# A change to a kernel

A Trainium2 kernel in raw Bass. Each change is traced through the code before it is run; then its result is given, and at the end why.

## The inputs

From the reference program:

~~~python
D_MODEL = 1024
BATCH = 1
SEQ = 1024
DEPTH = 1
DEC_BATCH = 8
DEC_SEQ = 4
PAST_LEN = 1024
PAGE_SIZE = 128
D_MIX = D_MODEL
M_HEADS = 4
M_HEAD_DIM = D_MIX // 2 // M_HEADS
D_M = M_HEADS * M_HEAD_DIM
M_CHUNK = 64
CONV_W = 4
N_HEADS = 8
N_HEAD_DIM = (D_MIX - D_M) // N_HEADS
D_N = N_HEADS * N_HEAD_DIM
KV_HEADS = 2
GQA = N_HEADS // KV_HEADS
D_CMP = 16
L_CMP = 2 * D_CMP
L_SEL = 64
TOP_N = 16
WINDOW = 512
Q_BLOCK = 128
SEL_RATIO = L_SEL // D_CMP
SLC_W = tuple([1.0] + [2.0] * (SEL_RATIO - 1) + [1.0])
ROT_DIM = N_HEAD_DIM // 4
ROPE_THETA = 500000.0
NORM_EPS = 1e-6
NEG = -1e30
FORCE = 1e4
KV_W = 2 * KV_HEADS * N_HEAD_DIM
SPLITS = (D_M, D_M, D_M, D_M, D_M, M_HEADS, M_HEADS, D_N, KV_W, KV_W, KV_W, 3 * N_HEADS, D_N)
D_IN = sum(SPLITS)
kernel_name = 'hymba_mlstm_nsa_decode_step'
_drawn_inputs = setup_inputs
def setup_inputs(seed: int = 0) -> dict:
    key = jax.random.key(seed)
    ks = jax.random.split(key, 24)
    f32 = jnp.float32
    n_pages = PAST_LEN // PAGE_SIZE
    n_used = DEC_BATCH * n_pages
    n_pool = n_used + max(n_used // 4, 1)
    win_buf = min(WINDOW, PAST_LEN)
    kvw = (2, KV_HEADS, N_HEAD_DIM)
    def nrm(k, shape, s=1.0):
        return s * jax.random.normal(k, shape, f32)
    page_table = jax.random.permutation(ks[9], n_pool)[:n_used].reshape(DEC_BATCH, n_pages).astype(jnp.int32)
    return {
        'x_prompt': nrm(ks[0], (BATCH, SEQ, D_MODEL)),
        'x_sample': nrm(ks[1], (DEC_BATCH, DEC_SEQ, D_MODEL)),
        'cache_kv_cmp': nrm(ks[2], (DEPTH, n_pool, PAGE_SIZE) + kvw),
        'cache_kv_sel': nrm(ks[3], (DEPTH, n_pool, PAGE_SIZE) + kvw),
        'cache_kv_win': nrm(ks[4], (DEPTH, DEC_BATCH, win_buf) + kvw),
        'state_conv': nrm(ks[5], (DEPTH, DEC_BATCH, CONV_W - 1, 2 * D_M)),
        'state_C': nrm(ks[6], (DEPTH, DEC_BATCH, M_HEADS, M_HEAD_DIM, M_HEAD_DIM), 0.05),
        'state_n': nrm(ks[7], (DEPTH, DEC_BATCH, M_HEADS, M_HEAD_DIM), 0.2),
        'state_m': nrm(ks[8], (DEPTH, DEC_BATCH, M_HEADS)),
        'page_table': page_table,
        'g_pre': 1.0 + nrm(ks[10], (DEPTH, D_MODEL), 0.05),
        'w_in': nrm(ks[11], (DEPTH, D_MODEL, D_IN), D_MODEL ** -0.5),
        'b_igate': nrm(ks[12], (DEPTH, M_HEADS), 0.1),
        'b_fgate': jnp.linspace(3.0, 6.0, M_HEADS, dtype=f32)[None, :] + nrm(ks[13], (DEPTH, M_HEADS), 0.1),
        'w_conv': nrm(ks[14], (DEPTH, CONV_W, 2 * D_M), CONV_W ** -0.5),
        'b_conv': nrm(ks[15], (DEPTH, 2 * D_M), 0.02),
        'w_cmp': nrm(ks[16], (DEPTH, 2, L_CMP, N_HEAD_DIM, N_HEAD_DIM), (L_CMP * N_HEAD_DIM) ** -0.5),
        'pe_cmp': nrm(ks[17], (DEPTH, 2, L_CMP, N_HEAD_DIM), 0.5),
        'w_out': nrm(ks[18], (DEPTH, D_MIX, D_MODEL), D_MIX ** -0.5),
        'g_post': 1.0 + nrm(ks[19], (DEPTH, D_MODEL), 0.05),
    }
def setup_inputs(seed=0):
    import zlib
    import numpy as np
    out = dict(_drawn_inputs(seed))
    spreads = {}
    factors = {}
    for name, (base, spread) in spreads.items():
        noise = np.random.default_rng([zlib.crc32(name.encode()), seed]).standard_normal(out[name].shape)
        drawn = base * np.exp(spread * noise) if base else spread * noise
        out[name] = jnp.asarray(drawn.astype(out[name].dtype))
    for name, factor in factors.items():
        out[name] = (out[name] * factor).astype(out[name].dtype)
    return out
~~~

## The kernel

This version passes the check below. Parts that the changes do not touch are left out, as marked.

~~~python
import math
from contextlib import ExitStack
import numpy as np
import concourse.bass as bass
from concourse import mybir
F32 = mybir.dt.float32
BF16 = mybir.dt.bfloat16
I32 = mybir.dt.int32
ALU = mybir.AluOpType
ACT = mybir.ActivationFunctionType
AX = mybir.AxisListType
P = 128
D = 1024
KC = D // P
T = 1024
NT = T // P
SB, ST = 8, 4
NS = SB * ST
TA = T + NS
MH, MD = 4, 128
DM = MH * MD
NH, ND, KVH = 8, 64, 2
GQ = NH // KVH
DN = NH * ND
KV = 2 * KVH * ND
CONV = 4
DCMP, LCMP = 16, 32
NCMP = T // DCMP
# ... lines 29 to 39 left out
C_Q, C_K, C_V, C_O, C_Z = 0, DM, 2 * DM, 3 * DM, 4 * DM
C_I = 5 * DM
# ... lines 42 to 45 left out
C_KVW = C_KVS + KV
C_G = C_KVW + KV
C_ZN = C_G + 3 * NH
D_IN = C_ZN + DN
GROUPS = [("q_m", C_Q, DM), ("k_m", C_K, DM), ("v_m", C_V, DM), ("o_m", C_O, DM), ("z_m", C_Z, DM),
          ("q_n", C_QN, DN), ("kv_cs", C_KVC, 2 * KV), ("kv_w", C_KVW, KV), ("z_n", C_ZN, DN)]
NG = len(GROUPS)
# ... lines 53 to 59 stand in the diff
K_OLD = K_CAUSAL + P
K_CMP = K_OLD + P
K_MT = K_CMP + NT * NCMP
K_ROPE = K_MT + P
K_END = K_ROPE + (NT + 1) * 2 * HALF
# ... lines 65 to 79 left out
def constant_tables():
# ... lines 81 to 115 left out
    for a in range(3):
        for h in range(MH):
            s[32 * a + h, S_HM + h] = 1
# ... lines 119 to 131 stand in the diff
        return "act"
    return "dve" if name in ("v_m", "z_m", "z_n") else "act"
# ... lines 134 to 140 stand in the diff
def build(nc, I, O):
    ctx = ExitStack()
    with ctx:
        ctx.enter_context(nc.allow_non_contiguous_dma(reason="small parameter rows"))
        sb = lambda name, shape, dt=F32: ctx.enter_context(nc.sbuf_tensor(name, shape, dt))
        sem = lambda name: ctx.enter_context(nc.semaphore(name))
        cst = sb("cst", [P, K_END])
        ident = cst[:, K_ID:K_ID + P]
        masks = sb("masks", [P, K_MT], BF16)
# ... lines 150 to 155 left out
        XT = sb("XT", [P, KC * TA])
        WR = sb("WR", [P, 2 * KC * 512])
# ... lines 158 to 160 left out
        VV = sb("VV", [P, NT * MH * (MD + 1)])
# ... lines 162 to 164 left out
        STG = sb("STG", [P, 2 * KV + 2 * 512])
        MT = sb("MT", [P, 5136])
        PS = ctx.enter_context(nc.psum_tensor("PS", [P, 8 * 512], F32))
        def bank(b, n=1):
            return PS[:, b * 512:(b + n) * 512]
        xt = XT[:, :].rearrange("p (k t) -> p k t", k=KC)
# ... lines 171 to 177 left out
        wr = WR[:, :].rearrange("p (s x) -> p s x", s=2)
        stage_kv = STG[:, 0:2 * KV].rearrange("p (s x) -> p s x", s=2)
        stage_s = STG[:, 2 * KV:2 * KV + 2 * P].rearrange("p (s x) -> p s x", s=2)
        xa = [(KT, QT)[i // 4][:, i % 4 * D:(i % 4 + 1) * D] for i in range(NT)] + [KVN[:, 0:D]]
        xsq = KVN[:, 3 * D:4 * D]
        raw = QN[:, 0:2 * (T + 3)].rearrange("p (s x) -> p s x", s=2)
# ... lines 184 to 190 stand in the diff
        rb = MT[:, 0:T].rearrange("p (a h t) -> p a h t", a=2, h=MH)
# ... lines 192 to 198 stand in the diff
        def cols(n):
            nonlocal o
# ... lines 201 to 204 left out
        par_rows = cols(P)
# ... lines 206 to 212 left out
        gates = cols(NT * 24).rearrange("p (i c) -> p i c", i=NT)
# ... lines 214 to 325 left out
        cxs = [VV[:, n * 2048:n * 2048 + 2048].rearrange("p (c h s n) -> p c h s n", c=2, h=KVH, s=8) for n in range(2)]
        kc_all = [XT[:, 3968 + n * P:3968 + (n + 1) * P] for n in range(SB)]
        vc_all = [XT[:, 4992:5120]] + [XT[:, 7960 + n * P:7960 + (n + 1) * P] for n in range(3)] \
            + [MT[:, 4608 + n * P:4608 + (n + 1) * P] for n in range(4)]
# ... lines 330 to 342 stand in the diff
        act_step = sem("act_step")
# ... lines 344 to 350 stand in the diff
        evac_dve = sem("evac_dve")
        stored_s = [sem(f"stored_s{n}") for n in range(2)]
# ... lines 353 to 484 left out
        OUT_ORDER = [(0, h, c) for h in range(2) for c in range(6)] + [(0, h, c) for h in range(2) for c in (6, 7)] \
# ... lines 486 to 513 left out
        def _(sp):
            xf = I["x_prompt"].rearrange("b t d -> (b t) d")
            xs = I["x_sample"].rearrange("b t d -> (b t) d")
            def load_x(i):
                if i < NT:
                    sp.dma_start(xa[i], xf[i * P:(i + 1) * P, :]).then_inc(x_in[i], 16)
                else:
                    sp.dma_start(xa[i][0:NS, :], xs).then_inc(x_in[i], 16)
            w = I["w_in"].rearrange("l (k p) c -> p (l k) c", p=P)
            def load_w(g):
                name, c0, width = GROUPS[g]
                if g >= 2:
                    sp.wait_ge(proj_done, first_tile(g - 1))
                if name in ("q_n", "z_n"):
                    dst = wr[:, g % 2, :].rearrange("p (k g h d) -> p k g h d", k=KC, g=GQ, h=KVH)
                    src = w[:, :, c0:c0 + width].rearrange("p k (h g d) -> p k h g d", h=KVH, g=GQ)
                    for k in range(KC):
                        for h in range(KVH):
                            sp.dma_start(dst[:, k, :, h, :], src[:, k, h, :, :]).then_inc(w_in_s[g % 2], 16)
                    return
                for q in range(4):
# ... lines 535 to 557 stand in the diff
            def store_mlstm():
                sp.wait_ge(gates_in, 3)
# ... lines 560 to 568 left out
            for g in range(NG):
                if g == 8:
# ... lines 571 to 573 left out
                    sp.dma_start(pe_rows, I["pe_cmp"].rearrange("l c (s r) d -> (l c s) (r d)", r=2)).then_inc(pe_in, 16)
                    sp.dma_start(conv_rows, I["state_conv"].rearrange("l b w c -> (l b w) c")).then_inc(pe_in, 16)
# ... lines 576 to 579 left out
                if g == 6:
                    for i in range(NT):
                        sp.wait_ge(evac_act, evacuated(first_tile(g) + i, "act"))
# ... lines 583 to 625 left out
            def load_wo(c):
                for h in range(KVH):
                    r = DM + (h * GQ + c - 4) * ND
                    sp.dma_start(wo[h * ND:(h + 1) * ND, c, :], I["w_out"][0, r:r + ND, :]).then_inc(wo_late, 16)
# ... lines 630 to 632 left out
            sp.wait_ge(rest_in, 2 * 16)
            sp.wait_ge(proj_done, ALL)
# ... lines 635 to 645 left out
            for a, b in ((0, P), (3 * 512, 8 * 512 + KV)):
                sp.dma_start(MT[0:NS, a:b].rearrange("t (k c) -> t k c", c=P), by_token[:, a // P:b // P, :]).then_inc(us_in, 16)
            for r in range(1, 2):
                sp.dma_start(MT[r * NS:(r + 1) * NS, 3 * 512:4 * 512].rearrange("t (k c) -> t k c", c=P), by_token[:, 12:16, :]).then_inc(st_in, 16)
            sp.dma_start(sct, I["sample_consts"]).then_inc(sct_in, 16)
            sp.dma_start(m0[0:MH, :], I["state_m"].rearrange("l b h -> h (l b)")).then_inc(st_in, 16)
            sp.dma_start(n_rows[0:NS, :], I["state_n"].rearrange("l b h k -> (l b h) k")).then_inc(st_in, 16)
            sp.dma_start(n_new[0:SB, :], I["state_n"].rearrange("l b h k -> (l b) (h k)")).then_inc(st_in, 16)
            for h in range(MH):
                sp.dma_start(c_all[h], I["state_C"][:, :, h, :, :].rearrange("l b v k -> v (l b) k")).then_inc(c_in[h], 16)
# ... lines 656 to 660 left out
            for name, k, c0 in (("s_kv_cmp", 7, 0), ("s_kv_sel", 7, KV)):
                sp.dma_start(O[name].rearrange("l b t x h d -> (l b t) (x h d)"), us[:, k, c0:c0 + KV]).then_inc(s_outs, 16)
# ... lines 663 to 666 left out
            for b in range(SB):
                sp.dma_start(O["s_conv"][0, b, :, :], MT[b * ST + 1:(b + 1) * ST, 512:1536]).then_inc(s_outs, 16)
# ... lines 669 to 681 left out
            sp.dma_start(gpost, I["g_post"].partition_broadcast(P)).then_inc(gp_in, 16)
# ... lines 683 to 693 left out
            for j in range(4):
                r, c = slice(j * NS, (j + 1) * NS), slice(j * 256, (j + 1) * 256)
                sp.dma_start(gpost_s[r, :], I["g_post"][:, c].partition_broadcast(NS)).then_inc(gp_in, 16)
# ... lines 697 to 718 left out
        def _(pool):
            steps = [0]
            def link(ins):
                steps[0] += 1
                ins.then_inc(pool_step, 1)
# ... lines 724 to 740 stand in the diff
            def rotate(x, trig, heads, tmp, rows=P):
                c = trig[0:rows, 0:HALF].unsqueeze(1).unsqueeze(1).broadcast_to([rows, heads, 2, HALF])
# ... lines 743 to 750 left out
            for g in (6, 7):
                for i in range(NT):
                    pool.wait_ge(evac_act, evacuated(first_tile(g) + i, "act"))
# ... lines 754 to 766 left out
            for i in range(NT):
                pool.wait_ge(q_turned, i + 1)
                if i:
                    pool.wait_ge(proj_done, ALL)
                    pool.wait_ge(q_rot, i)
                x = qn[:, i, :].rearrange("p (h x) -> p h x", h=NH)[:, :, 0:2 * HALF].rearrange("p h (a d) -> p h a d", a=2)
                rotate(x, trig[:, i, :], NH, rq if i else rq0).then_inc(q_rot, 1)
# ... lines 774 to 777 left out
                nc.gpsimd.tensor_tensor(p8, p8, s8.unsqueeze(2).broadcast_to([P, NH, NCMP]), ALU.mult).then_inc(pc_scaled, 1)
# ... lines 779 to 799 left out
            xq = us[:, 6, :].rearrange("p (h x) -> p h x", h=NH)[:, :, 0:2 * HALF].rearrange("p h (a d) -> p h a d", a=2)
            rotate(xq, strig, NH, rq, NS).then_inc(s_rot, 1)
            for k, c0 in ((7, KV), (8, 0)):
                pool.wait_ge(s_rot, 1 if k == 7 else 2)
                xk = us[:, k, c0:c0 + P].rearrange("p (h x) -> p h x", h=KVH)[:, :, 0:2 * HALF]
                rotate(xk.rearrange("p h (a d) -> p h a d", a=2), strig, KVH, rtmp, NS).then_inc(s_rot, 1)
# ... lines 806 to 812 stand in the diff
            def link(ins):
                steps[0] += 1
                ins.then_inc(act_step, 1)
                act.wait_ge(act_step, steps[0])
            pr = par_rows
            act.dma_start(pr[0:8, :], I["g_pre"].rearrange("l (k p) -> (l k) p", p=P)).then_inc(params_in, 16)
            act.dma_start(pr[8:40, :], I["w_conv"].rearrange("l j (k p) -> (l j k) p", p=P)).then_inc(params_in, 16)
            act.dma_start(pr[40:48, :], I["b_conv"].rearrange("l (k p) -> (l k) p", p=P)).then_inc(params_in, 16)
            act.dma_start(bias_i[0:MH, :], I["b_igate"].rearrange("l h -> h l")).then_inc(params_in, 16)
            act.dma_start(bias_f[0:MH, :], I["b_fgate"].rearrange("l h -> h l")).then_inc(params_in, 16)
            act.wait_ge(zeros_ready, 1)
# ... lines 824 to 830 stand in the diff
                                     scale=1.0 / D, bias=eps_col[0:rows, :]).then_inc(ss_ready, 1)
            def evac_sample(n, k):
                act.wait_ge(proj_done, n + 1)
                m = SLOTS.index(k)
                if m >= 2:
                    act.wait_ge(stored_s[m % 2], m // 2 * 16)
                r = sample_rows(k)
# ... lines 838 to 874 stand in the diff
            def load_rows(c):
                if c:
# ... lines 877 to 881 left out
            def conv_tanh(u):
                act.wait_ge(conv_done, u + 1)
                dst = (qt if u < 4 else kt)[:, u % 4, :]
                nc.scalar.activation(dst, acc[:, u % 2, :], ACT.Tanh).then_inc(tanh_done, 1)
# ... lines 886 to 892 stand in the diff
                    conv_tanh(u - 1)
            conv_tanh(7)
            evac_sample(first_tile(2) + NT, 3)
            load_rows(0)
            act.wait_ge(gcols_ready, 3)
            for i in range(NT):
                n = first_tile(3) + i
                act.wait_ge(proj_done, n + 1)
                nc.scalar.activation(GM[:, i * DM:(i + 1) * DM], bank(4 + n % 4), ACT.Tanh, scale=0.5)\
                    .then_inc(evac_act, 1)
            evac_sample(first_tile(3) + NT, 4)
            for i in range(NT):
                n = first_tile(4) + i
                act.wait_ge(proj_done, n + 1)
                if i >= 2:
                    act.wait_ge(gated, i - 1)
                nc.scalar.activation(ztmp[:, i % 2, :], bank(4 + n % 4), ACT.Tanh, scale=0.5).then_inc(ztanh, 1)
            evac_sample(first_tile(4) + NT, 5)
            act.wait_ge(qk_ready, 8)
            act.wait_ge(x_turned, NT + 1)
            for n in range(first_tile(5), first_tile(8)):
# ... lines 914 to 917 left out
                else:
                    act.wait_ge(proj_done, n + 1)
                    if g == 5:
                        nc.scalar.activation(qn[:, i, :], b, ACT.Copy, scale=ND ** -0.5).then_inc(evac_act, 1)
                    elif g == 6:
# ... lines 923 to 925 left out
                        nc.scalar.activation(kvn[:, i, 0:KV], b[:, KV:2 * KV], ACT.Copy).then_inc(evac_act, 1)
                    else:
                        nc.scalar.activation(kvn[:, i, KV:2 * KV], b[:, 0:KV], ACT.Copy).then_inc(evac_act, 1)
# ... lines 929 to 953 left out
            def aux_act(i, part):
                if part == 0:
                    act.wait_ge(q_turned, i + 1)
                    nc.scalar.activation(qraw_of(i), bank(aux_bank(i, part)), ACT.Copy).then_inc(qraw_ready, 1)
# ... lines 958 to 964 left out
                else:
# ... lines 966 to 968 left out
                    nc.scalar.activation(ptc, bank(7), ACT.Copy).then_inc(ptc_ready, 1)
            act.wait_ge(h_ready, NT)
            for r in range(TILES[8]):
                n = first_tile(8) + r
                act.wait_ge(proj_done, n + 1)
# ... lines 974 to 992 left out
            nc.scalar.activation(ctmp_s, accs, ACT.Tanh).then_inc(s_tanh_done, 1)
# ... lines 994 to 1031 left out
            nc.scalar.activation(gsig[0:NS, :], us[:, 0, MROW_G:MROW_G + 24], ACT.Tanh, scale=0.5).then_inc(f_act, 1)
            act.wait_ge(qk_rows_turned, 1)
            nc.scalar.activation(us[:, 1, :], bank(2)[0:NS, :], ACT.Copy)
            nc.scalar.activation(us[:, 2, :], bank(3)[0:NS, :], ACT.Copy).then_inc(qk_rows_ready, 1)
# ... lines 1036 to 1061 left out
            nc.scalar.activation(kn_t, bank(3)[:, 384:384 + 2 * NS], ACT.Copy).then_inc(f_act, 1)
# ... lines 1063 to 1067 left out
            def load_wo(c):
                if c < 4:
                    act.dma_start(wo[:, c, :], I["w_out"][0, c * P:(c + 1) * P, :]).then_inc(wo_in, 16)
                else:
                    for h in range(KVH):
                        r = DM + (h * GQ + c - 4) * ND
                        act.dma_start(wo[h * ND:(h + 1) * ND, c, :], I["w_out"][0, r:r + ND, :]).then_inc(wo_in, 16)
            for h in range(MH):
                for half in range(2):
                    act.wait_ge(c_turned, 2 * h + half + 1)
                    if h >= 2 and half == 0:
                        act.wait_ge(num_done, h - 1)
                    nc.scalar.activation(cts[h % 2][:, 4 * half:4 * half + 4, :],
                                         bank(2 + half).rearrange("p (b k) -> p b k", b=4), ACT.Copy).then_inc(ct_ready, 1)
# ... lines 1082 to 1092 left out
            def square(n):
                i, half = divmod(n, 2)
# ... lines 1095 to 1107 left out
            def store(i):
# ... lines 1109 to 1111 left out
                if i + 2 < NT:
                    act.dma_start(xr[:, i % 2, :], I["x_prompt"][0, (i + 2) * P:(i + 3) * P, :]).then_inc(xr_in[i % 2], 16)
# ... lines 1114 to 1127 left out
            nc.scalar.activation(yrs_s, bank(1)[:, 0:1], ACT.Sqrt, scale=1.0 / D, bias=eps_col).then_inc(ys_act, 1)
# ... lines 1129 to 1133 left out
        def _(dve):
            steps = [0]
            def link(ins):
                steps[0] += 1
# ... lines 1138 to 1149 stand in the diff
                    ins = nc.vector.tensor_tensor(xt[:, 4 * half:4 * half + 4, i * P:i * P + rows], b, g, ALU.mult)
                ins.then_inc(xt_ready, 1)
            for i in range(NT + 1):
# ... lines 1153 to 1157 left out
                if i == 1:
                    take_parameters()
                if i:
# ... lines 1161 to 1172 stand in the diff
            link(nc.vector.scalar_tensor_tensor(fl, fp, 0.0, fl, op0=ALU.min, op1=ALU.subtract))
            nc.vector.tensor_tensor_scan(gm_m, fl, ig, 0.0, ALU.add, ALU.max).then_inc(gates_in, 1)
            link(nc.vector.tensor_tensor_scan(gb, gmask, fl, 0.0, ALU.mult, ALU.add))
            dve.wait_ge(gates_in, 2)
            link(nc.vector.tensor_tensor(ga, ig, gb, ALU.subtract))
# ... lines 1178 to 1186 left out
            link(nc.vector.tensor_tensor(by_chunk(ge), by_chunk(ga), wkc[0:MH, :].unsqueeze(2).broadcast_to([MH, NT, P]),
                                         ALU.add))
# ... lines 1189 to 1197 stand in the diff
                for j in range(3):
                    ins = nc.vector.scalar_tensor_tensor(a, r[:, j:j + T], w_par[:, j, u:u + 1], a,
# ... lines 1200 to 1208 left out
            def gate_columns():
                for half in range(2):
                    dve.wait_ge(gcols_turned, half + 1)
                    src = bank(half).rearrange("p (c a x) -> p c a x", c=4, a=4)[:, :, 0:3, 0:MH]
# ... lines 1213 to 1219 stand in the diff
                if u:
                    silu(u - 1)
# ... lines 1222 to 1225 left out
            for i in range(NT):
                n = first_tile(2) + i
                dve.wait_ge(proj_done, n + 1)
                nc.vector.tensor_copy(vv[:, i, :, 0:MD], bank(4 + n % 4).rearrange("p (h d) -> p h d", h=MH))\
                    .then_inc(evac_dve, 1)
            for i in range(NT):
# ... lines 1232 to 1235 left out
                dve.wait_ge(evac_dve, evacuated(n, "dve"))
# ... lines 1237 to 1378 left out
            dve.wait_ge(proj_done, ALL)
# ... lines 1380 to 1385 left out
            def scale(p, h):
# ... lines 1387 to 1530 left out
            def scale_rows(n):
                i, half = divmod(n, 2)
# ... lines 1533 to 1541 left out
                tt(yr[:, i % 2, c], bank(2 + 3 * half), gpost[:, c], ALU.mult).then_inc(y_tmp, 1)
# ... lines 1543 to 1557 left out
            for g in range(2):
# ... lines 1559 to 1567 left out
                dve.wait_ge(g_pe, GPE(g, "gates"))
# ... lines 1569 to 1656 left out
            rows_until(2 * NT)
            finish_rows(NT - 1)
# ... lines 1659 to 1675 stand in the diff
                    pe.wait_ge(xt_ready, i - 1)
                for k in range(KC):
# ... lines 1678 to 1698 stand in the diff
                for c in range(NT):
                    ins = nc.tensor.transpose(bank(c // 4)[:, c % 4 * P:(c % 4 + 1) * P], g4[:, c * P:(c + 1) * P], ident)
                    if c % 4 == 3:
                        ins.then_inc(gcols_turned, 1)
# ... lines 1703 to 1710 stand in the diff
                hs = lambda h: slice(h * P, (h + 1) * P)
                if stage == 0:
# ... lines 1713 to 1723 left out
                elif stage == 1:
                    pe.wait_ge(m1_used, c + 1)
                    if c == 0:
                        pe.wait_ge(zeros_ready, ZEROS + 1)
# ... lines 1728 to 1776 left out
            def turn_values(q):
# ... lines 1778 to 1780 left out
                nc.tensor.transpose(bank(1)[:, P:2 * P], vct_bd, ident).then_inc(vc_turned, 1)
            idb = masks[:, K_ID:K_ID + P]
            def aux(i, part):
                if part == 0:
                    if i:
                        pe.wait_ge(ptc_ready, i)
                    for g in range(GQ):
                        ins = nc.tensor.transpose(bank(aux_bank(i, part))[:, g * P:(g + 1) * P], qn[:, i, g * P:(g + 1) * P], ident)
# ... lines 1789 to 1795 stand in the diff
                        mask = masks[:, K_CMP + i * NCMP:K_CMP + (i + 1) * NCMP].unsqueeze(1).broadcast_to([P, KVH, NCMP])
                        ins = mm(b.rearrange("p (h n) -> p h n", h=KVH), idb, mask, start=False, stop=True)
                    ins.then_inc(sc_done, 1)
                elif part == 2:
# ... lines 1800 to 1802 left out
                    for g in range(GQ):
                        ins = nc.tensor.transpose(bank(aux_bank(i, part))[:, g * P:(g + 1) * P], qn[:, i, g * P:(g + 1) * P], ident)
                    ins.then_inc(qr_turned, 1)
                else:
                    pe.wait_ge(pc_scaled, i + 1)
                    pe.wait_ge(qz_ready, i + 1)
                    for g in range(GQ):
# ... lines 1810 to 1816 stand in the diff
                if g == 8:
                    pe.wait_ge(c_ready, NT)
                    for h in range(MH):
                        nc.tensor.transpose(bank(1)[:, h * P:(h + 1) * P], ct[:, NT % 2, h, 0:MD], ident)
                    nc.tensor.transpose(bank(2)[0:MH, 0:P], ct[:, NT % 2, :, MD], ident)
                    nc.tensor.transpose(bank(2)[0:24, P:2 * P], pconv, ident).then_inc(fin_turned, 1)
# ... lines 1823 to 1839 stand in the diff
                        if r == 2:
                            pe.wait_ge(pe_in, 2 * 16)
                            pe.wait_ge(hm_ready, NT)
                            for k in range(8):
                                nc.tensor.transpose(bank(0)[:, P + 24 * k:P + 24 * k + 24], conv_rows[:, k * P:(k + 1) * P],
                                                    ident[0:24, 0:24])
                            nc.tensor.transpose(bank(0)[:, 0:32], pe_rows, ident[0:32, 0:32]).then_inc(pe_turned, 1)
# ... lines 1847 to 1920 left out
            pe.wait_ge(evac_act, evacuated(ALL - 1, "act"))
            pe.wait_ge(evac_dve, evacuated(ALL - 1, "dve"))
            aux(0, 3)
            for p in range(NT * PAIRS):
# ... lines 1925 to 1928 left out
                if p % PAIRS == 2:
# ... lines 1930 to 1932 left out
                    mm(bank(6), vc_bd, ptc, start=True, stop=False, skip_group_check=True).then_inc(oc_done, 1)
# ... lines 1934 to 2000 left out
            mm(bank(3)[0:SB, :], s_col(S_BMASK, SB)[0:NS, :], kis[0:NS, :], start=True, stop=True).then_inc(f_pe, 1)
# ... lines 2002 to 2030 left out
            mm(bank(7)[:, 0:P], ones_c.to_broadcast([P, P]), prods, start=False, stop=True).then_inc(f_pe, 1)
# ... lines 2032 to 2039 left out
            def fill(n):
                for m in range(filled[0], filled[0] + n):
                    i, half, c = OUT_ORDER[m]
# ... lines 2043 to 2150 left out
            mm(bank(1)[:, 0:1], s_col(S_SAME, P), yss_s, start=True, stop=True).then_inc(ys_pe, 1)
# ... lines 2152 to 2166 left out
    arrays, ins, outs = {}, {}, {}
# ... lines 2168 to 2170 left out
        ins[name] = nc.dram_tensor(f"in_{name}", a.shape, mybir.dt.from_np(a.dtype), kind="ExternalInput").ap()
    for name, a in zip(("consts", "sample_consts"), tables):
        arrays[f"in_{name}"] = a
        ins[name] = nc.dram_tensor(f"in_{name}", a.shape, F32, kind="ExternalInput").ap()
# ... lines 2175 to 2179 left out
~~~

## The check

Each version is built for the chip and then run in the instruction-level simulator with its race detector on. The run must end, and the outputs must be finite and agree with the reference within bounds. A version can fail by a data race, a semaphore race, a deadlock, NaN or inf, wrong values, a read of memory that it has not written, or a refusal by the build. The simulator fills memory that was never written with NaN and refuses most reads of bytes that still belong to an earlier tile.

## Change 1, to the kernel above

~~~diff
--- before.py
+++ after.py
@@ -53,7 +53,6 @@
 BY_COLUMNS = ("q_m", "k_m", "z_n")
 THIRD = TA // 3
 TILES = [DM // P * 3 if name in BY_COLUMNS else NT + 1 for name, _, _ in GROUPS]
-MISC = 3
 MROW_I, MROW_F, MROW_G = 0, 32, 64
 K_ID = 0
 K_CAUSAL = K_ID + P
@@ -119,13 +118,11 @@
             s[32 * a + h, S_RS + a] = 1
     return c, s
 def first_tile(g):
-    return MISC + sum(TILES[:g])
+    return sum(TILES[:g])
 def tile_of(n):
     g = max(g for g in range(NG) if first_tile(g) <= n)
     return g, n - first_tile(g)
 def evac_engine(n):
-    if n < MISC:
-        return "act"
     g, r = tile_of(n)
     name = GROUPS[g][0]
     if name not in BY_COLUMNS and r == NT:
@@ -134,7 +131,9 @@
 def evacuated(n, engine):
     return sum(evac_engine(m) == engine for m in range(n + 1))
 def weights_in(g):
-    return 16 * sum(2 * KC if GROUPS[m][0] in ("q_n", "z_n") else 4 for m in range(g % 2, g + 1, 2))
+    return 16 * sum(2 * KC if GROUPS[m][0] in ("q_n", "z_n") else 4 if m else 3 for m in range(g % 2, g + 1, 2))
+def column_tile(u, third):
+    return 2 * third + u if u < 2 else 3 * u + third
 def sample_rows(k):
     return NS if k == 0 else NS * (GROUPS[k - 1][2] // P)
 SLOTS = [0] + [g + 1 for g in range(NG) if GROUPS[g][0] not in BY_COLUMNS]
@@ -184,7 +183,7 @@
         acc = QN[:, 2 * (T + 3):2 * (T + 3) + 2 * T].rearrange("p (s x) -> p s x", s=2)
         ig, fp, ge, fl = (VV[0:MH, n * T:(n + 1) * T] for n in range(4))
         gm_m, gb, ga, gt = (GM[0:MH, n * T:(n + 1) * T] for n in range(4))
-        gt_rows = VV[MROW_G:MROW_G + 3 * NH, 0:T]
+        raw_rows, gt_rows = VV[0:2 * MH, 0:T], VV[32:64, 0:T]
         ztmp = KTR[:, 0:1024].rearrange("p (s x) -> p s x", s=2)
         rw = MT[:, 0:T]
         o = T
@@ -192,7 +191,7 @@
         rm, dmat, qi, ki, wt, an = (MT[:, o + n * 512:o + (n + 1) * 512] for n in range(6))
         o += 6 * 512
         ct = MT[:, o:o + 2 * MH * (MD + 1)].rearrange("p (s h d) -> p s h d", s=2, h=MH)
-        wmisc = MT[:, T:T + KC * P].rearrange("p (k c) -> p k c", k=KC)
+        wmisc = MT[:, T:T + KC * 32].rearrange("p (k c) -> p k c", k=KC)
         g4 = MT[:, T + 1024:T + 2048]
         gmask = MT[0:MH, T + 2048:T + 3072]
         o = 0
@@ -330,13 +329,13 @@
         ktb = VV[:, 0:2048].rearrange("p (s x) -> p s x", s=4)
         ps_ = [VV[:, 2048:2048 + PAST + NS], VV[:, 3104:3104 + WIN + NS]]
         pts = [STG[:, 0:9 * P].rearrange("p (k x) -> p k x", k=9), pts_win.rearrange("p (k x) -> p k x", k=5)]
-        consts_in = sem("consts_in")
+        w_first = sem("w_first")
         rest_in = sem("rest_in")
         params_in = sem("params_in")
         wmisc_in = sem("wmisc_in")
         x_in = [sem(f"x_in{n}") for n in range(NT + 1)]
         w_in_s = [sem(f"w_in{n}") for n in range(2)]
-        masks_ready = sem("masks_ready")
+        gate_done = sem("gate_done")
         zeros_ready = sem("zeros_ready")
         pool_step = sem("pool_step")
         dve_step = sem("dve_step")
@@ -344,7 +343,7 @@
         ss_ready = sem("ss_ready")
         x_scaled = sem("x_scaled")
         x_turned = sem("x_turned")
-        par_turned = sem("par_turned")
+        gate_rows = sem("gate_rows")
         xt_ready = sem("xt_ready")
         proj_done = sem("proj_done")
         evac_act = sem("evac_act")
@@ -535,23 +534,29 @@
                     sp.dma_start(wr[:, g % 2, q * 2 * width:(q + 1) * 2 * width].rearrange("p (k c) -> p k c", k=2),
                                  w[:, 2 * q:2 * q + 2, c0:c0 + width]).then_inc(w_in_s[g % 2], 16)
             load_x(0)
-            sp.dma_start(ident, I["consts"][:, K_ID:K_ID + P]).then_inc(consts_in, 16)
+            sp.dma_start(ident, I["consts"][:, K_ID:K_ID + P]).then_inc(x_in[0], 16)
             load_x(1)
             load_x(2)
-            sp.wait_ge(zeros_ready, 3)
-            for row, c0, width in ((MROW_I, C_I, 2 * MH), (MROW_G, C_G, 3 * NH)):
-                sp.dma_start(wmisc[:, :, row:row + width], w[:, :, c0:c0 + width]).then_inc(wmisc_in, 16)
+            w0 = wr[:, 0, :].rearrange("p (k c) -> p k c", k=KC)
+            sp.dma_start(w0[:, :, 0:P], w[:, :, 0:P]).then_inc(w_first, 16)
             for i in range(3, NT + 1):
                 load_x(i)
+            for u in range(1, 4):
+                sp.dma_start(w0[:, :, u * P:(u + 1) * P], w[:, :, u * P:(u + 1) * P]).then_inc(w_in_s[0], 16)
+            for row, c0, width in ((0, C_I, 2 * MH), (2 * MH, C_G, 3 * NH)):
+                sp.dma_start(wmisc[:, :, row:row + width], w[:, :, c0:c0 + width]).then_inc(wmisc_in, 16)
             sp.dma_start(cst[:, K_CAUSAL:K_END], I["consts"][:, K_CAUSAL:K_END]).then_inc(rest_in, 16)
             sp.dma_start(table[:, :].rearrange("o (b n) -> o b n", b=SB), I["page_table"].rearrange("(o b) n -> o b n", o=1)).then_inc(rest_in, 16)
-            load_w(0)
             load_w(1)
+            sp.wait_ge(gate_rows, 1)
+            sp.dma_start(fp, raw_rows[MH:2 * MH, :]).then_inc(rest_in, 16)
             def store_sample(k):
-                n = 2 if k == 0 else first_tile(k - 1) + NT
                 r = sample_rows(k)
                 m = SLOTS.index(k) % 2
-                sp.wait_ge(evac_act, evacuated(n, "act"))
+                if k == 0:
+                    sp.wait_ge(gate_rows, 2)
+                else:
+                    sp.wait_ge(evac_act, evacuated(first_tile(k - 1) + NT, "act"))
                 sp.dma_start(US[k, 0:r, :], stage_s[0:r, m, :]).then_inc(stored_s[m], 16)
             sp.dma_start(O["s_kv_win"][0, :, 0:WIN - ST, :, :, :].rearrange("b t x h d -> b (t x h d)"),
                          I["cache_kv_win"][0, :, ST:WIN, :, :, :].rearrange("b t x h d -> b (t x h d)")).then_inc(win_copied, 16)
@@ -724,17 +729,15 @@
                 pool.wait_ge(pool_step, steps[0])
             nc.gpsimd.memset(eps_col, EPS).then_inc(zeros_ready, 1)
             nc.gpsimd.memset(lns_col, LNS).then_inc(zeros_ready, 1)
-            nc.gpsimd.memset(wmisc, 0.0).then_inc(zeros_ready, 1)
+            nc.gpsimd.memset(stage_s[0:NS, 0, :], 0.0).then_inc(zeros_ready, 1)
             nc.gpsimd.memset(g4, 0.0).then_inc(zeros_ready, 1)
             nc.gpsimd.memset(dec_rows, 0.0).then_inc(zeros_ready, 1)
             nc.gpsimd.memset(raw[:, :, 0:3], 0.0).then_inc(zeros_ready, 1)
             link(nc.gpsimd.memset(gmask, 1.0))
             nc.gpsimd.memset(gmask.rearrange("p (c t) -> p c t", t=P)[:, :, 0:1], 0.0).then_inc(zeros_ready, 1)
-            pool.wait_ge(wmisc_in, 2 * 16)
-            nc.gpsimd.tensor_copy(wmisc[:, :, MROW_F:MROW_F + MH], wmisc[:, :, MROW_I + MH:MROW_I + 2 * MH]).then_inc(zeros_ready, 1)
             pool.wait_ge(gcols_ready, 3)
             nc.gpsimd.memset(vv[:, :, :, MD:MD + 1], 1.0).then_inc(zeros_ready, 1)
-            pool.wait_ge(masks_ready, 1)
+            pool.wait_ge(xt_ready, NT + 2)
             nc.gpsimd.memset(ones_c, 1.0)
             nc.gpsimd.memset(kc_bd, 0.0)
             nc.gpsimd.memset(vct_bd, 0.0).then_inc(blocks_zeroed, 1)
@@ -806,7 +809,7 @@
             pool.wait_ge(s_rot, 3)
             for b in range(3, SB):
                 sort_sample(b)
-        ZEROS = 8
+        ZEROS = 7
         @block.scalar
         def _(act):
             steps = [0]
@@ -824,7 +827,7 @@
             link(nc.scalar.activation(xsq[:, 0:1], eps_col, ACT.Sqrt))
             for i in range(NT + 1):
                 rows = P if i < NT else NS
-                act.wait_ge(x_in[i], 16)
+                act.wait_ge(x_in[i], 16 if i else 2 * 16)
                 link(nc.scalar.activation(xsq[0:rows, :], xa[i][0:rows, :], ACT.Square,
                                           accum_out=ssum[0:rows, i:i + 1]))
                 nc.scalar.activation(rstd[0:rows, i:i + 1], ssum[0:rows, i:i + 1], ACT.Sqrt,
@@ -838,37 +841,43 @@
                 nc.scalar.activation(stage_s[0:r, m % 2, :], bank(4 + n % 4)[0:r, 0:P], ACT.Copy)\
                     .then_inc(evac_act, 1)
             act.wait_ge(zeros_ready, ZEROS)
-            for half in range(2):
-                act.wait_ge(proj_done, half + 1)
-                t = slice(half * 512, half * 512 + 512)
-                b = bank(4 + half)
-                nc.scalar.activation(ig[:, t], b[MROW_I:MROW_I + MH, :], ACT.Copy)
-                nc.scalar.activation(fp[:, t], b[MROW_F:MROW_F + MH, :], ACT.Copy)
-                nc.scalar.activation(gt_rows[:, t], b[MROW_G:MROW_G + 3 * NH, :], ACT.Tanh, scale=0.5)\
-                    .then_inc(evac_act, 1)
-            evac_sample(2, 0)
             def take_third(u, third):
-                n = first_tile(u // 4) + 3 * (u % 4)
-                act.wait_ge(proj_done, n + third + 1)
-                b, t = bank(4 + (n + third) % 4), third * THIRD
+                n = column_tile(u, third)
+                act.wait_ge(proj_done, n + 1)
+                b, t = bank(4 + n % 4), third * THIRD
                 w = min(THIRD, T - t)
                 ins = nc.scalar.activation(raw[:, u % 2, 3 + t:3 + t + w], b[:, 0:w], ACT.Copy)
                 if third == 2:
                     ins = nc.scalar.activation(sqk[:, u, :], b[:, w:THIRD], ACT.Copy)
                 ins.then_inc(evac_act, 1)
+            for third in range(2):
+                for u in range(2 - third):
+                    take_third(u, third)
+            act.wait_ge(gate_done, 1)
+            by_bank = lambda x: x.rearrange("p (b x) -> p b x", b=2)[:, :, 0:P]
+            by_tile = lambda x, j: x.rearrange("p (b j t) -> p b j t", b=2, j=4)[:, :, j, :]
+            for j in range(4):
+                nc.scalar.activation(by_tile(raw_rows, j), by_bank(bank(0, 2)[32 * j:32 * j + 2 * MH, :]), ACT.Copy)
+            for j in range(4):
+                ins = nc.scalar.activation(by_tile(gt_rows, j), by_bank(bank(0, 2)[32 * j:32 * j + 32, :]), ACT.Tanh, scale=0.5)
+            ins.then_inc(gate_rows, 1)
+            act.wait_ge(gate_done, 2)
+            for n, c in enumerate((MROW_I, MROW_F)):
+                nc.scalar.activation(stage_s[0:NS, 0, c:c + MH], bank(2)[0:NS, n * MH:(n + 1) * MH], ACT.Copy)
+            nc.scalar.activation(stage_s[0:NS, 0, MROW_G:MROW_G + 3 * NH], bank(2)[0:NS, 2 * MH:32], ACT.Copy).then_inc(gate_rows, 1)
+            take_third(1, 1)
             act.wait_ge(gates_in, 1)
             link(nc.scalar.activation(ge, ge, ACT.Exp))
             nc.scalar.activation(fl, ge, ACT.Ln, bias=1.0).then_inc(gates_exp, 1)
-            take_third(0, 0)
             act.wait_ge(gates_in, 2)
             nc.scalar.activation(g4[64:64 + MH, :], gm_m, ACT.Exp, scale=-1.0)
-            take_third(0, 1)
+            take_third(0, 2)
             act.wait_ge(gates_in, 3)
             nc.scalar.activation(rw[32:32 + MH, :], gt, ACT.Exp)
             act.wait_ge(gates_in, 4)
             nc.scalar.activation(g4[32:32 + MH, :], ge, ACT.Exp, bias=lns_col[0:MH, :])
             nc.scalar.activation(dec_rows[0:MH, :], wkc[0:MH, :], ACT.Exp).then_inc(gates_exp, 1)
-            take_third(0, 2)
+            take_third(1, 2)
             act.wait_ge(gates_exp, 2)
             for a in range(2):
                 act.dma_start(RB[a, :, :], rw[32 * a:32 * a + MH, :]).then_inc(rows_stored, 16)
@@ -886,7 +895,7 @@
             for u in range(8):
                 if u >= 2:
                     act.wait_ge(conv_done, u - 1)
-                if u:
+                if u >= 2:
                     for third in range(3):
                         take_third(u, third)
                 if u >= 1:
@@ -1138,12 +1147,12 @@
                 ins.then_inc(dve_step, 1)
                 dve.wait_ge(dve_step, steps[0])
             def take_parameters():
-                dve.wait_ge(par_turned, 1)
+                dve.wait_ge(x_turned, 2)
                 link(nc.vector.tensor_copy(par, bank(4)[:, 0:48]))
                 link(nc.vector.tensor_scalar(par[:, 8:48], par[:, 8:48], 0.5, None, op0=ALU.mult))
             def turn_in(i):
                 rows = P if i < NT else NS
-                dve.wait_ge(x_turned, i + 1)
+                dve.wait_ge(x_turned, i + 2 if i else 1)
                 for half in range(2):
                     b = bank(i % 2 * 2 + half)[:, 0:4 * rows].rearrange("p (k t) -> p k t", k=4)
                     g = par[:, 4 * half:4 * half + 4].unsqueeze(2).broadcast_to([P, 4, rows])
@@ -1161,12 +1170,12 @@
                     turn_in(i - 1)
             turn_in(NT)
             dve.wait_ge(rest_in, 2 * 16)
-            dve.wait_ge(consts_in, 16)
-            nc.vector.tensor_copy(masks[:, :], cst[:, 0:K_MT]).then_inc(masks_ready, 1)
-            dve.wait_ge(evac_act, 2)
+            nc.vector.tensor_copy(masks[:, :], cst[:, 0:K_MT]).then_inc(xt_ready, 1)
+            dve.wait_ge(gate_rows, 1)
             dve.wait_ge(zeros_ready, ZEROS)
             dve.wait_ge(params_in, 5 * 16)
             link(nc.vector.tensor_scalar(ig, ig, bias_i[0:MH, :], None, op0=ALU.add))
+            dve.wait_ge(rest_in, 3 * 16)
             link(nc.vector.tensor_scalar(fp, fp, bias_f[0:MH, :], None, op0=ALU.add))
             nc.vector.scalar_tensor_tensor(ge, fp, -1.0, fp, op0=ALU.mult, op1=ALU.min).then_inc(gates_in, 1)
             dve.wait_ge(gates_exp, 1)
@@ -1189,9 +1198,9 @@
             link(nc.vector.tensor_scalar(g4[0:MH, :], ga, LNS, None, op0=ALU.add))
             nc.vector.tensor_tensor(wkc[0:MH, :], wkc[0:MH, :], mprev[0:MH, :], ALU.add).then_inc(gates_in, 1)
             def conv(u):
-                n = first_tile(u // 4) + 3 * (u % 4)
+                n = column_tile(u, 2)
                 r, a = raw[:, u % 2, :], acc[:, u % 2, :]
-                dve.wait_ge(evac_act, evacuated(n + 2, "act"))
+                dve.wait_ge(evac_act, evacuated(n, "act"))
                 link(nc.vector.tensor_copy(pconv[:, 3 * u:3 * u + 3], r[:, T:T + 3]))
                 link(nc.vector.tensor_scalar(a, r[:, 3:3 + T], w_par[:, 3, u:u + 1], par[:, 40 + u:41 + u],
                                              op0=ALU.mult, op1=ALU.add))
@@ -1213,7 +1222,7 @@
                     nc.vector.tensor_copy(gcol[:, 4 * half:4 * half + 4, :, :], src).then_inc(gcols_ready, 1)
                 dve.wait_ge(gcols_turned, 3)
                 nc.vector.tensor_copy(dec, bank(2)[:, 0:MH * NT].rearrange("p (h c) -> p h c", h=MH))
-                nc.vector.tensor_scalar(gates, bank(2)[:, 64:64 + NT * 24].rearrange("p (i c) -> p i c", i=NT), 1.0, 0.25,
+                nc.vector.tensor_scalar(gates, bank(2)[:, 64:64 + NT * 32].rearrange("p (i c) -> p i c", i=NT)[:, :, 2 * MH:], 1.0, 0.25,
                                         op0=ALU.add, op1=ALU.mult).then_inc(gcols_ready, 1)
             for u in range(8):
                 conv(u)
@@ -1659,17 +1668,7 @@
         @block.tensor
         def _(pe):
             mm = nc.tensor.matmul
-            pe.wait_ge(consts_in, 16)
-            def gate_rows(i):
-                pe.wait_ge(xt_ready, i + 1)
-                if i == 0:
-                    pe.wait_ge(zeros_ready, ZEROS)
-                for k in range(KC):
-                    ins = mm(bank(4 + i // 4)[:, i % 4 * P:(i % 4 + 1) * P], wmisc[:, k, :], xt[:, k, i * P:(i + 1) * P],
-                             start=k == 0, stop=k == KC - 1)
-                if i % 4 == 3:
-                    ins.then_inc(proj_done, 1)
-            for i in range(NT + 1):
+            def turn_x(i):
                 rows = P if i < NT else NS
                 pe.wait_ge(x_scaled, i + 1)
                 if i >= 2:
@@ -1678,21 +1677,28 @@
                     ins = nc.tensor.transpose(bank(i % 2 * 2 + k // 4)[:, k % 4 * rows:(k % 4 + 1) * rows],
                                               xa[i][0:rows, k * P:(k + 1) * P], ident[0:rows, 0:rows])
                 ins.then_inc(x_turned, 1)
-                if i == 0:
-                    pe.wait_ge(params_in, 5 * 16)
-                    nc.tensor.transpose(bank(4)[:, 0:48], par_rows[0:48, :], ident[0:48, 0:48]).then_inc(par_turned, 1)
-                else:
-                    gate_rows(i - 1)
-            pe.wait_ge(xt_ready, NT + 1)
+            turn_x(0)
+            pe.wait_ge(params_in, 5 * 16)
+            nc.tensor.transpose(bank(4)[:, 0:48], par_rows[0:48, :], ident[0:48, 0:48]).then_inc(x_turned, 1)
+            for i in range(1, 3):
+                turn_x(i)
             def free_bank(n):
                 if n >= 4:
                     e = evac_engine(n - 4)
                     pe.wait_ge(evac_act if e == "act" else evac_dve, evacuated(n - 4, e))
                 return bank(4 + n % 4)
-            b = free_bank(2)
-            for k in range(KC):
-                ins = mm(b[0:NS, 0:P], xt[:, k, T:TA], wmisc[:, k, :], start=k == 0, stop=k == KC - 1)
-            ins.then_inc(proj_done, 1)
+            def gate_products():
+                pe.wait_ge(xt_ready, NT + 1)
+                pe.wait_ge(wmisc_in, 2 * 16)
+                for i0 in range(0, NT, 4):
+                    for k in range(KC):
+                        for j in range(4):
+                            t = (i0 + j) * P
+                            ins = mm(bank(i0 // 4)[32 * j:32 * j + 32, 0:P], wmisc[:, k, :], xt[:, k, t:t + P], start=k == 0, stop=k == KC - 1)
+                ins.then_inc(gate_done, 1)
+                for k in range(KC):
+                    ins = mm(bank(2)[0:NS, 0:32], xt[:, k, T:TA], wmisc[:, k, :], start=k == 0, stop=k == KC - 1)
+                ins.then_inc(gate_done, 1)
             def gate_columns():
                 pe.wait_ge(gates_exp, 2)
                 pe.wait_ge(gates_in, 4)
@@ -1703,8 +1709,7 @@
                 for h in range(MH):
                     mm(bank(2)[:, h * NT:(h + 1) * NT], ident[:, h:h + 1].to_broadcast([P, P]), dec_rows, start=True, stop=True)
                 for i in range(NT):
-                    ins = nc.tensor.transpose(bank(2)[:, 64 + 24 * i:88 + 24 * i], gt_rows[:, i * P:(i + 1) * P],
-                                              ident[MROW_G:MROW_G + 24, MROW_G:MROW_G + 24])
+                    ins = nc.tensor.transpose(bank(2)[:, 64 + 32 * i:96 + 32 * i], gt_rows[:, i * P:(i + 1) * P], ident[32:64, 32:64])
                 ins.then_inc(gcols_turned, 1)
             def step(stage, c):
                 ts = slice(c * P, (c + 1) * P)
@@ -1789,7 +1794,7 @@
                     ins.then_inc(q_turned, 1)
                 elif part == 1:
                     pe.wait_ge(qraw_ready, i + 1)
-                    pe.wait_ge(masks_ready, 1)
+                    pe.wait_ge(xt_ready, NT + 2)
                     for g in range(GQ):
                         b = bank(aux_bank(i, part))[:, g * P:(g + 1) * P]
                         mm(b, qraw_of(i)[:, g * P:(g + 1) * P], kc_bd, start=True, stop=False)
@@ -1810,7 +1815,8 @@
                         ins = nc.tensor.transpose(bank(aux_bank(i, part))[:, g * P:(g + 1) * P], pc[:, g * P:(g + 1) * P], ident)
                     ins.then_inc(pct_turned, 1)
             for g, (name, c0, width) in enumerate(GROUPS):
-                pe.wait_ge(w_in_s[g % 2], weights_in(g))
+                if g:
+                    pe.wait_ge(w_in_s[g % 2], weights_in(g))
                 w = wr[:, g % 2, 0:KC * width].rearrange("p (k c) -> p k c", k=KC)
                 if g == 1:
                     gate_columns()
@@ -1823,17 +1829,31 @@
                 for r in range(TILES[g]):
                     n = first_tile(g) + r
                     b = free_bank(n)
+                    u, third = (r % 2, r // 2) if g == 0 and r < 6 else divmod(r, 3)
+                    if g == 0 and r == 0:
+                        pe.wait_ge(xt_ready, 3)
+                        pe.wait_ge(w_first, 16)
+                    if g == 0 and r == 1:
+                        pe.wait_ge(w_in_s[0], weights_in(0))
+                    if g == 0 and r == 2:
+                        pe.wait_ge(xt_ready, 6)
+                    if g == 0 and r == 4:
+                        gate_products()
                     for k in range(KC):
                         f = dict(start=k == 0, stop=k == KC - 1)
                         if name in BY_COLUMNS:
-                            ins = mm(b[:, 0:THIRD], w[:, k, r // 3 * P:(r // 3 + 1) * P],
-                                     xt[:, k, r % 3 * THIRD:(r % 3 + 1) * THIRD], **f)
+                            ins = mm(b[:, 0:THIRD], w[:, k, u * P:(u + 1) * P], xt[:, k, third * THIRD:(third + 1) * THIRD], **f)
+                            if g == 0 and r < 3 and k % 4 == 3:
+                                if k == KC - 1:
+                                    ins.then_inc(proj_done, 1)
+                                turn_x(3 + 2 * r + k // 4)
                         elif r == NT:
                             for j in range(width // P):
                                 ins = mm(b[j * NS:(j + 1) * NS, 0:P], xt[:, k, T:TA], w[:, k, j * P:(j + 1) * P], **f)
                         else:
                             ins = mm(b[:, 0:width], xt[:, k, r * P:(r + 1) * P], w[:, k, :], **f)
-                    ins.then_inc(proj_done, 1)
+                    if g or r >= 3:
+                        ins.then_inc(proj_done, 1)
                     if mstep(n):
                         step(*mstep(n))
                     if g == 8:
~~~

### Trace

1. The hunks in order.
   - MISC goes; `first_tile` starts at 0; `weights_in` counts 3 DMAs for group 0; `column_tile` orders units 0 and 1 by third.
   - VV gets `raw_rows` (partitions 0:8) and `gt_rows` (32:64). `wmisc` shrinks to 32 columns.
   - Semaphores `w_first`, `gate_done`, `gate_rows` replace `consts_in`, `masks_ready`, `par_turned`.
   - SP: ident increments `x_in[0]`; group 0 weights arrive in four pieces; `fp` is filled by a DMA on `rest_in`; `store_sample(0)` waits on `gate_rows`.
   - Pool: slot 0 of `stage_s` is zeroed, ZEROS is 7, masks are awaited on `xt_ready`.
   - ACT: new gate evacuation from banks 0 to 2, new order of thirds.
   - DVE: shifted `x_turned` counts, a new `rest_in` wait, gates read 32 wide.
   - PE: transposes interleaved with tiles 0 to 2 (banks 0 to 3 beside 4 to 6), and `gate_products` before tile 4.

2. Are the tile order and the token ranges right? THIRD is 352. For r = 0..5, `(r % 2, r // 2)` gives (0,0),(1,0),(0,1),(1,1),(0,2),(1,2), and `column_tile` inverts this. From r = 6, `divmod` gives (2,0) and `3*u+third` = 6. Third 0 needs columns 0..351, so 3 token tiles: `xt_ready` 3. Third 1 ends at 703, so 6 tiles: `xt_ready` 6. Third 2 ends at 1055; `gate_products` has waited for 9. All match.

3. Can the interleaved transposes stall PE? Tile 0 issues `turn_x(3)` and `turn_x(4)`, tile 1 issues 5 and 6, tile 2 issues 7 and 8. `turn_x(3)` wants `xt_ready` 2. Tile 2 waits for 6, and `turn_x(5)` was issued in tile 1. DVE needs only transposes and scaling for these, so there is no cycle. Only other banks are written, so the open accumulation in bank 4, 5 or 6 keeps its bits. `proj_done` rises at `k == KC - 1` for r < 3 and after the loop otherwise: once per tile.

4. `x_turned`: tile 0 gives 1, parameters 2, tile 1 gives 3, tile 8 gives 10. DVE waits 2 for parameters, then 1 for tile 0, then i + 2. All match. ACT still has `act.wait_ge(x_turned, NT + 1)`, now one short of the last transpose. Can it overwrite `xa[8]` in KVN early? The printed `kvn` writes also follow `act.wait_ge(proj_done, n + 1)` with n in group 6 or later, and those matmuls follow `turn_x(8)`; the Trainium skill (TensorE) states that MATMULs complete in program order. Closed.

5. Ident: ACT waits `2 * 16` on `x_in[0]`, the full total of its two DMAs, before `ss_ready`. PE reaches ident through `x_scaled`, whose deciding DVE lines are left out. Bank 4: DVE takes the parameters before it raises `xt_ready`, and tile 0 waits for 3.

6. Weights: tile 0 reads columns 0:128 under `w_first`. Tile 1 waits for 48 from three DMAs. Group 2's loads on `w_in_s[0]` wait for `proj_done` 12, after PE's wait. Ordered.

7. Gate products: outputs start at partitions 0, 32, 64, 96 with 32 columns, all legal column tiles. Four groups are open in one bank, but in different quadrants, and zero regions are per bank and quadrant. Banks 0 to 2 are free because `xt_ready` 9 means DVE has read them. ACT copies partitions 32j..32j+7 to 0..7 and 32j..32j+31 to 32..63, aligned starts. `by_tile` places j at token tile 4b + j, matching `i0 + j`.

8. Gate columns: 64 + 32·7 + 32 = 320 columns of bank 2. Rows 8..31 of each block are the 24 gates; DVE's `[:, :, 2 * MH:]` is 24 wide. `stage_s` slot 0 gets I at 0:4, F at 32:36, G at 64:88 over a zeroed row, and the memset is inside the seven counted increments.

9. Bank recycling: ACT evacuates n = 0, 1, 2, then the gates, then 3, 4, 5. PE at n = 4, 5, 6 needs counts 1, 2, 3; n = 7 needs 4, which comes after the gates and needs nothing beyond tile 4's `gate_products`. `conv(0)` waits for 5 and `conv(1)` for 6. No cycle.

10. Now `rest_in`. Before the change two DMAs raised it, cst and table, and the wait was `2 * 16`, the total. Now there is a third: `sp.wait_ge(gate_rows, 1)` and then `sp.dma_start(fp, raw_rows[MH:2 * MH, :]).then_inc(rest_in, 16)`. DVE still has `dve.wait_ge(rest_in, 2 * 16)` followed by the masks copy out of `cst[:, 0:K_MT]`. Does anything keep the third increment behind that wait?

11. Following what the third DMA needs: `gate_rows` 1 comes from ACT after `gate_done` 1. PE's `gate_products` waits for `xt_ready` NT + 1 = 9 and `wmisc_in` 32. The ninth `xt_ready` is `turn_in(NT)`, which DVE executes before its `rest_in` wait; the masks copy gives the tenth. ACT on the way waits for `proj_done` 1..3 and `zeros_ready` 7. None of these printed waits depends on cst or table having landed, nor on DVE having passed its wait.

12. Does the shared SP queue order them? The Trainium skill (DMA) says completion is not FIFO per issuing engine, and that DMAs in flight on one semaphore can fill each other's count. So 32 can be met by table plus fp, or by partial counts of all three, while cst is still landing. On a usual schedule cst lands long before the gate rows, so values would be right; what is missing is the order. The later 48 wait is a total and sound, but it comes after the masks copy. SP's own later `rest_in` 32 wait follows much further work.

13. fp data itself: source partitions 4..7, `ig` add touches 0..3, and DVE adds to fp only after 48. Disjoint and ordered.

14. Weighing: counts, banks and shapes hold. The one unclosed place is DVE's partial wait of 32 on `rest_in`, which different increments can meet on every build of this program. The forecast is that the race detector reports it as a semaphore race; the same gap also leaves the cst read unordered, which is the less likely label. A checker that took one queue's DMAs as ordered would let the version pass.

Verdict before the run: it fails with a semaphore race (chance of passing: 27 in 100).

### Result

The version failed with a semaphore race.

~~~text
SemaphoreRace: SP (I-75) increments semaphore 101:rest_in from 32 to 48 and is not ordered after DVE (I-4288)'s wait for it >= 32, which can be met by SP (I-68) (incremented it to 16), SP (I-69) (incremented it to 32) and also by SP (I-69) (incremented it to 32) and this update: on hardware the wait may pass after either.
~~~

## Trying a fix

Steps 10 to 12 found it: `SP (I-75)` is the `fp` DMA taking `rest_in` from 32 to 48, `I-68` and `I-69` load `cst` and `table`, and `DVE (I-4288)` waits for 32. Making SP wait for 32 first orders `I-75` after both counted increments.

~~~diff
--- before.py
+++ after.py
@@ -550,4 +550,5 @@
             load_w(1)
             sp.wait_ge(gate_rows, 1)
+            sp.wait_ge(rest_in, 2 * 16)
             sp.dma_start(fp, raw_rows[MH:2 * MH, :]).then_inc(rest_in, 16)
             def store_sample(k):
~~~

The third increment now follows both counted ones, so DVE's wait for 32 and SP's later one prove that `cst` and `table` landed; DVE's 48 stays the full total. Neither load depends on `fp`, so the added wait cannot deadlock, and no semaphore is added. The remaining risk is a second fault hidden by this early report, such as in the four interleaved groups per bank or the gate copies. Chance of passing: 77 in 100.

The patched version passed the check.

The pass confirms that the added wait ended the reported race and that no second fault showed; the patched version was not run on a chip. The patch cures the fault and keeps every line of the change. It gives up an overlap: the `fp` copy and SP's later work now also wait for both loads, though the copy itself reads neither. The forecast's named risks did not appear, and no run tested those hunks alone.

## Why change 1 failed

A wait for at least a count is safe from an increment that it did not count when that increment is ordered after the wait, or after the increments that the wait counted. In the failing version neither held. The patch supplies the second form through SP's own wait for 32, although the chain to the `fp` DMA still bypasses DVE's wait. The shared SP queue alone does not supply it, since the Trainium skill (DMA) says that completion is not FIFO per issuing engine. Before the change no third increment existed: 32 was the total of `rest_in`, so the wait could only be met by both loads.

On a chip the early wait could let DVE copy masks before cst has landed. By the skill page that is a real hazard, though unlikely given the long chain; not run.

The trace in hindsight. The forecast of the trace was right, and steps 10 to 12 decided it. Recounted: `rest_in` totals 48 against a wait for 32; `xt_ready` stands at 9 before that wait; `x_turned` ends at 10; the gate transposes end at column 320. Step 5 left the DVE lines between `ss_ready` and `x_scaled` to left-out code. The result settles the doubt of step 14 whether the checker takes one queue's DMAs as ordered: for these increments of `rest_in` it does not. The patched version keeps the interleaving, bank and count changes of steps 2 to 9, and together they passed the check.

To carry over. When a change adds a DMA increment to a semaphore that already has a wait for its former total, check that the new increment is ordered after that wait, or after the increments that the wait counted, for example because the issuing engine has itself waited for the former total. A place later in the same queue is not enough.
